# A change to a kernel

A Trainium2 kernel in Tile. Each change is traced through the code before it is run; then its result is given, and at the end why.

## The inputs

From the reference program:

~~~python
D_MODEL = 1024
BATCH = 1
SEQ = 1024
DEPTH = 2
N_A_LAYERS = DEPTH // 2
N_B_LAYERS = DEPTH - N_A_LAYERS
GLA_HEADS = 4
GLA_DK = D_MODEL // 2
GLA_DV = D_MODEL
GLA_HK = GLA_DK // GLA_HEADS
GLA_HV = GLA_DV // GLA_HEADS
GLA_GATE_RANK = 16
GLA_GATE_NORM = 16.0
GLA_CHUNK = 64
DIFF_HEADS = 8
DIFF_HD = D_MODEL // (2 * DIFF_HEADS)
DIFF_VD = 2 * DIFF_HD
DIFF_QK = DIFF_HEADS * 2 * DIFF_HD
DIFF_V = DIFF_HEADS * DIFF_VD
Q_BLOCK = 128
ROPE_THETA = 10000.0
D_FF = 2816
CONV_WIDTH = 3
EPS = 1e-6
kernel_name = 'yoco_gla_diffattn_convffn'
_drawn_inputs = setup_inputs
def setup_inputs(seed: int = 0) -> dict:
    key = jax.random.key(seed)
    ks = jax.random.split(key, 24)
    def nrm(k, shape, scale):
        return jax.random.normal(k, shape, jnp.float32) * scale
    def gain(k, shape):
        return 1.0 + 0.02 * jax.random.normal(k, shape, jnp.float32)
    D = D_MODEL
    return {
        'x': nrm(ks[0], (BATCH, SEQ, D), 1.0),
        'attn_norm_w': gain(ks[1], (DEPTH, D)),
        'ffn_norm_w': gain(ks[2], (DEPTH, D)),
        'gla_w_qkvg': nrm(ks[3], (N_A_LAYERS, D, 2 * GLA_DK + 2 * GLA_DV), D ** -0.5),
        'gla_w_gk1': nrm(ks[4], (N_A_LAYERS, D, GLA_GATE_RANK), D ** -0.5),
        'gla_w_gk2': nrm(ks[5], (N_A_LAYERS, GLA_GATE_RANK, GLA_DK), GLA_GATE_RANK ** -0.5),
        'gla_b_gk': nrm(ks[6], (N_A_LAYERS, GLA_DK), 0.1),
        'gla_onorm_w': gain(ks[7], (N_A_LAYERS, GLA_HV)),
        'gla_w_o': nrm(ks[8], (N_A_LAYERS, GLA_DV, D), GLA_DV ** -0.5),
        'kv_norm_w': gain(ks[9], (D,)),
        'w_kv': nrm(ks[10], (D, DIFF_QK + DIFF_V), D ** -0.5),
        'diff_w_q': nrm(ks[11], (N_B_LAYERS, D, DIFF_QK), D ** -0.5),
        'diff_lambda': nrm(ks[12], (N_B_LAYERS, 4, DIFF_HD), 0.1),
        'diff_subln_w': gain(ks[13], (N_B_LAYERS, DIFF_VD)),
        'diff_w_o': nrm(ks[14], (N_B_LAYERS, DIFF_V, D), DIFF_V ** -0.5),
        'ffn_w_in': nrm(ks[15], (DEPTH, D, 2 * D_FF), D ** -0.5),
        'ffn_conv_w': nrm(ks[16], (DEPTH, CONV_WIDTH, 2 * D_FF), CONV_WIDTH ** -0.5),
        'ffn_conv_b': nrm(ks[17], (DEPTH, 2 * D_FF), 0.02),
        'ffn_w_out': nrm(ks[18], (DEPTH, D_FF, D), D_FF ** -0.5),
        'final_norm_w': gain(ks[19], (D,)),
    }
def setup_inputs(seed=0):
    import zlib
    import numpy as np
    out = dict(_drawn_inputs(seed))
    spreads = {}
    factors = {'ffn_norm_w': 2.716,
     'gla_onorm_w': 3.798,
     'kv_norm_w': 3.954,
     'diff_subln_w': 5.78,
     'final_norm_w': 2.83}
    for name, (base, spread) in spreads.items():
        noise = np.random.default_rng([zlib.crc32(name.encode()), seed]).standard_normal(out[name].shape)
        drawn = base * np.exp(spread * noise) if base else spread * noise
        out[name] = __import__('jax').numpy.asarray(drawn.astype(out[name].dtype))
    for name, factor in factors.items():
        out[name] = (out[name] * factor).astype(out[name].dtype)
    return out
~~~

## The kernel

This version passes the check below. Parts that the changes do not touch are left out, as marked.

~~~python
import math
from collections import deque
from contextlib import ExitStack
import concourse.bass as bass
import concourse.tile as tile
from concourse import mybir
from concourse._compat import with_exitstack
F32 = mybir.dt.float32
F32R = mybir.dt.float32r
BF16 = mybir.dt.bfloat16
AF = mybir.ActivationFunctionType
ALU = mybir.AluOpType
AX = mybir.AxisListType
P = 128
S = 1024
D = 1024
ND = D // P
NB = S // P
HALF = 512
EPS = 1e-6
GH, GK, GV, GR = 4, 128, 256, 16
AH, HD, VD = 8, 64, 128
DFF = 2816
NF = DFF // P
NSLOT = 44
DORD = (0, 4, 1, 5, 2, 6, 3, 7)
T256 = 7
WIN = 4
# ... lines 29 to 35 stand in the diff
LAM_INIT = 0.8 - 0.6 * math.exp(-0.3 * 1)
NEG = -3.0e38
G_ATTN0, G_FFN0, G_FFN1, G_KV, G_ATTN1, G_FINAL = range(6)
@with_exitstack
def trunk(
    ctx: ExitStack,
    tc: tile.TileContext,
    xT: bass.AP,
# ... lines 44 to 50 left out
    w_in: bass.AP,
# ... lines 52 to 64 left out
):
    nc = tc.nc
    PE, ACT, DVE, POOL = nc.tensor, nc.scalar, nc.vector, nc.gpsimd
    const = ctx.enter_context(tc.tile_pool(name="const", bufs=1))
    up = ctx.enter_context(tc.tile_pool(name="up", bufs=NSLOT))
    sm = ctx.enter_context(tc.tile_pool(name="sm", bufs=3))
    pp = ctx.enter_context(tc.tile_pool(name="pp", bufs=8, space=bass.MemoryType.PSUM))
    dram = ctx.enter_context(tc.tile_pool(name="dram", bufs=1, space=bass.MemoryType.DRAM))
    count = [0]
    def uid(s):
        count[0] += 1
        return f"{s}_{count[0]}"
    def U(name, dt=F32):
        return up.tile([P, 1026], dt, tag="u", name=uid(name))[:, 0:1024]
    def rawtile(name):
        return up.tile([P, 1024], F32, tag="raw", name=uid(name), bufs=4)
    def PS(name):
        return pp.tile([P, 512], F32, tag="p", name=uid(name))
    def H(hf):
        return slice(hf * HALF, (hf + 1) * HALF)
    def tt(eng, o, a, b, op):
        eng.tensor_tensor(out=o, in0=a, in1=b, op=op)
    def stt(eng, o, a, s, b, op0, op1):
        eng.scalar_tensor_tensor(out=o, in0=a, scalar=s, in1=b, op0=op0, op1=op1)
    def lo_of(eng, lo, x, hi, scale=1.0):
        stt(eng, lo, x, scale, hi.bitcast(F32), ALU.mult, ALU.subtract)
    ctx.enter_context(tc.manual_schedule(engines={PE.engine, ACT.engine, nc.sync.engine}))
    ACT.preload_act_table_set("natural_log_exp_and_others")
    gains_sb = const.tile([P, 6, ND], F32, name="gains_sb")
    nc.sync.dma_start(gains_sb, gains.rearrange("p (g d) -> p g d", g=6))
    ones = const.tile([P, P], F32, name="ones")
    POOL.memset(ones, 1.0)
    nhalf = const.tile([P, NB], F32, name="nhalf")
    POOL.memset(nhalf, -0.5)
    def gain(g, d):
        return gains_sb[:, g, d:d + 1]
    plan = []
    for c in range(1):
        plan.append((gk1, None))
    for hd in range(GH):
        for j in range(6):
            plan.append((w_gla[hd * 6 + j], None))
# ... lines 107 to 113 stand in the diff
        for j in range(4):
            plan.append((w_v[c * 4 + j], (G_KV, 2 * j, 2)))
    plan_v(0)
    plan_v(1)
    for hh in range(AH):
        plan.append((w_k[hh], (G_KV, 0, 8)))
        plan.append((w_q[hh], (G_ATTN1, 0, 8)))
    for j in range(ND):
# ... lines 122 to 138 stand in the diff
            emit_piece()
# ... lines 140 to 151 stand in the diff
            gi, k0, nk = g
            rv = raw.rearrange("p (k n) -> p k n", k=nk)
            gb = gains_sb[:, gi, k0:k0 + nk].unsqueeze(2).broadcast_to([P, nk, 1024 // nk])
            tt(eng, rv, rv, gb, ALU.mult)
        ACT.activation(hi, raw, AF.Copy)
        if eng is POOL:
            tt(POOL, lo, raw, hi.bitcast(F32), ALU.subtract)
        else:
            lo_of(DVE, lo, raw, hi)
        ready.append((hi, lo))
    def halves(x, name, eng=None):
        t = U(name, F32R)
        ACT.activation(t[:, H(0)], x, AF.Copy)
        if eng is POOL:
            tt(POOL, t[:, H(1)], x, t[:, H(0)].bitcast(F32), ALU.subtract)
# ... lines 167 to 193 stand in the diff
        while len(ready) < n and (pair or loaded or nxt[0] < len(plan)):
            emit_split(eng)
        while nxt[0] < len(plan) and (not loaded if plan[nxt[0]][-1] == "pair" else
                                      len(loaded) + len(ready) < max(n, LOADS)):
            emit_load()
    def take():
        prefetch(1)
        r = ready.popleft()
        prefetch(AHEAD)
        return r
    def proj_half(w, X, hf, ps=None, ks=range(ND)):
        wh, wl = (t.rearrange("p (k n) -> p k n", k=ND) for t in w)
        o = PS("pf") if ps is None else ps
        for k in ks:
            xh, xl = X[k]
            PE.matmul(o, wh[:, k], xh[:, H(hf)], start=(k == 0), stop=False)
            PE.matmul(o, wl[:, k], xh[:, H(hf)], start=False, stop=False)
            PE.matmul(o, wh[:, k], xl[:, H(hf)], start=False, stop=(k == ND - 1))
        return o
    def proj_F(w, X):
        return [proj_half(w, X, hf) for hf in range(2)]
    def rsqrt_small(y, ssq_ps, n, width, eps=None):
        rsqrt_end(y, width, *rsqrt_begin(ssq_ps, n, width, eps))
    def rsqrt_begin(ssq_ps, n, width, eps=None):
        m = sm.tile([P, NB], F32, tag="rs_m", name=uid("rs_m"))[:, 0:width]
        y0 = sm.tile([P, NB], F32, tag="rs_y", name=uid("rs_y"))[:, 0:width]
        if eps is None:
            DVE.tensor_scalar(out=m, in0=ssq_ps, scalar1=1.0 / n, scalar2=EPS, op0=ALU.mult, op1=ALU.add)
        else:
            stt(DVE, m, ssq_ps, 1.0 / n, eps, ALU.mult, ALU.add)
        tt(POOL, y0, m, nhalf[:, 0:width], ALU.pow)
        return m, y0
    def rsqrt_end(y, width, m, y0):
        t = sm.tile([P, NB], F32, tag="rs_t", name=uid("rs_t"))[:, 0:width]
        tt(DVE, t, m, y0, ALU.mult)
        tt(DVE, t, t, y0, ALU.mult)
        DVE.tensor_scalar(out=t, in0=t, scalar1=-0.5, scalar2=1.5, op0=ALU.mult, op1=ALU.add)
        tt(DVE, y, y0, t, ALU.mult)
    def bcast_rows(col8, sl):
        ps = PS("rb")
        for i, b in enumerate(range(sl.start // P, sl.stop // P)):
            PE.matmul(ps[:, i * P:(i + 1) * P], col8[:, b:b + 1].broadcast_to([P, P]), ident, start=True, stop=True)
        return ps
    def split(x, scale=1.0, eng=DVE):
        xh = U("xh", F32R)
        xl = U("xl", F32R)
        ACT.activation(xh, x, AF.Copy, scale=scale)
        if eng is POOL:
            tt(POOL, xl, x, xh.bitcast(F32), ALU.subtract)
        else:
            lo_of(DVE, xl, x, xh, scale)
        return xh, xl
    class Norm:
        pool_adds = ND - 1
        def __init__(self, g=None, want_split=True):
            self.X, self.n, self.g, self.want = [], 0, g, want_split
        def add(self, x):
            d = self.n
            self.n += 1
            if self.want:
                self.X.append(split(x, scale=1.0 if self.g is None else gain(self.g, d)))
            if d == 0:
                self.acc = U("ssq")
                tt(POOL, self.acc, x, x, ALU.mult)
            else:
                sq = U("sq")
                ACT.activation(sq, x, AF.Square)
                tt(POOL if d < self.pool_adds else DVE, self.acc, self.acc, sq, ALU.add)
        def finish1(self):
            st = PS("st")
            for b in range(NB):
                PE.matmul(st[:, b:b + 1], self.acc[:, b * P:(b + 1) * P], ones[:, 0:1], start=True, stop=True)
            self.rtok = sm.tile([P, NB], F32, tag="rtok", name=uid("rtok"), bufs=2)
            rsqrt_small(self.rtok, st[:, 0:NB], D, NB)
        def finish2(self):
# ... lines 269 to 309 stand in the diff
            self.acc = U("ssq")
            self.rtok = sm.tile([P, NB], F32, tag="rtok", name=uid("rtok"), bufs=2)
            self.rbc = U("rbc")
        def add(self, d, sl, x):
            if sl == H(0) and self.hs is not None:
                nc.sync.dma_start(self.hs[d], x)
            a, x = self.acc[:, sl], x[:, sl]
            if sl not in (H(0), H(1)) or sl.start in self.begun:
                sq = U("sq")[:, 0:sl.stop - sl.start]
                ACT.activation(sq, x, AF.Square)
                tt(DVE, a, a, sq, ALU.add)
            else:
                self.begun.add(sl.start)
                ACT.activation(a, x, AF.Square)
            if self.X[d] is None:
                self.X[d] = (U("xh", F32R), U("xl", F32R)) if self.g is None else U("hg")
            t = self.X[d]
            if self.g is None:
                ACT.activation(t[0][:, sl], x, AF.Copy)
                lo_of(DVE, t[1][:, sl], x, t[0][:, sl])
            else:
                ACT.activation(t[:, sl], x, AF.Copy, scale=gain(self.g, d))
        def finish1(self, sl):
            self.begin(sl)
            self.end(sl)
        def begin(self, sl):
            st = PS("st")
            b0, b1 = sl.start // P, sl.stop // P
            for b in range(b0, b1):
                PE.matmul(st[:, b:b + 1], self.acc[:, b * P:(b + 1) * P], ones[:, 0:1], start=True, stop=True)
            self.rs = rsqrt_begin(st[:, b0:b1], D, b1 - b0)
        def end(self, sl):
            b0, b1 = sl.start // P, sl.stop // P
            rsqrt_end(self.rtok[:, b0:b1], b1 - b0, *self.rs)
        def spread(self, sl):
            ps = bcast_rows(self.rtok, sl)[:, 0:sl.stop - sl.start]
            if self.g is None:
                DVE.tensor_copy(self.rbc[:, sl], ps)
# ... lines 348 to 351 left out
        def finish2(self, sl):
            self.spread(sl)
            if self.g is not None:
                for q in range(sl.start, sl.stop, 256):
                    self.write(slice(q, q + 256), range(ND), (2, 5))
# ... lines 357 to 367 left out
    hs = [[dram.tile([P, S], F32, name=f"hs{l}_{d}") for d in range(ND)] for l in range(2)]
    td = [[dram.tile([P, 7, 2, HALF], F32, name=f"td{l}_{j}") for j in range((NF // 2 + 1) // 2)] for l in range(2)]
    nm = Norm(G_ATTN0)
    X = nm.X
# ... lines 372 to 379 left out
        for hf in range(2):
# ... lines 381 to 389 left out
        for hf in range(2):
# ... lines 391 to 412 left out
    class Decay:
        def __init__(self, hd):
            self.hd = hd
# ... lines 416 to 442 left out
    class Head:
        def __init__(self, hd):
            self.hd = hd
            self.V = [U("v"), U("v")]
            self.W = [U("wg"), U("wg")]
            self.og, self.a, self.ssq = {}, {}, {}
            self.st = None
# ... lines 450 to 482 left out
        def vg(self, n):
            if n == 0:
                self.ws = [take() for _ in range(4)]
            ps = PS("vg")
# ... lines 487 to 522 left out
        def outputs(self, n):
# ... lines 524 to 542 left out
            if i == 0:
                self.ssq[j] = sm.tile([P, NB], F32, tag="ossq", name=uid("ossq"), bufs=2)
# ... lines 545 to 567 left out
    def begin(hd):
        hds[hd] = Head(hd)
# ... lines 570 to 574 left out
        for hf in range(2):
# ... lines 576 to 585 left out
    for hd in range(GH):
# ... lines 587 to 593 left out
        for n in range(NB):
# ... lines 595 to 604 left out
    O = []
    def og_load(k):
        t = rawtile("ogr")
        nc.sync.dma_start(t, od[k // 2][:, k % 2])
        O.append(split(t))
    for k in range(OGP):
        after(GH - 1, 12 - OGP + k, og_load, k)
    def run_side(u):
        for f, a in side.pop(u, ()):
            f(*a)
    for hd in range(GH):
        begin(hd)
        for u in range(12):
            if u < 2:
                hds[hd].q(u)
            elif u < 4:
                hds[hd].k(u - 2)
            else:
                hds[hd].vg(u - 4)
# ... lines 624 to 635 stand in the diff
    prev = hds[GH - 1]
    for e in range(2):
        oh, ol = U("oh", F32R), U("ol", F32R)
        for j in range(2):
            src = prev.og[j][:, H(e)]
# ... lines 641 to 660 stand in the diff
        nonlocal AHEAD
        nonlocal LOADS
        F = nm.f
        FS = ("11", "t2", "21", "t3", "t1", "t4", "22")
        up_tiles = {}
# ... lines 666 to 699 stand in the diff
                for t in ut:
                    POOL.memset(t[:, 0:2], 0.0)
                up_tiles[i] = ut
            w = take()
# ... lines 704 to 711 stand in the diff
                PE.matmul(o, wl, xh, start=False, stop=False)
                PE.matmul(o, wh, xl, start=False, stop=(k == ND // 2 - 1))
            return o
        def conv_0(f, ut):
            c = U("c")
            ACT.activation(c, ut[:, 2:2 + S], AF.Identity, scale=cv[:, l, f, 2:3], bias=cv[:, l, f, 3:4])
            return c
        def conv_1(f, ut, c):
            stt(DVE, c, ut[:, 1:1 + S], cv[:, l, f, 1:2], c, ALU.mult, ALU.add)
            stt(DVE, c, ut[:, 0:S], cv[:, l, f, 0:1], c, ALU.mult, ALU.add)
        ca, cg = {}, {}
        def conv_a(i):
# ... lines 724 to 726 left out
        def conv_g0(i):
            cg[i] = conv_0(NF + i, up_tiles[i][1])
            conv_1(NF + i, up_tiles.pop(i)[1], cg[i])
        def conv_g1(i):
            gt = cg.pop(i)
            ACT.activation(gt, gt, AF.Silu)
            a = ca.pop(i)
            tt(DVE, a, a, gt, ALU.mult)
# ... lines 735 to 738 left out
        def spill_m():
            for dst, src in spills:
                nc.sync.dma_start(dst, src.rearrange("p (n t) -> p n t", n=2) if len(dst.shape) == 3 else src)
            spills.clear()
        def mix(i):
            m, a = ca.pop("m"), ca.pop("a")
            b11, b12, b21, b22 = m[:, H(0)], m[:, H(1)], a[:, H(0)], a[:, H(1)]
# ... lines 746 to 748 left out
            tt(POOL, t[:, H(0)], b12, b11, ALU.subtract)
            tt(POOL, t[:, H(1)], b22, t[:, H(0)], ALU.subtract)
# ... lines 751 to 755 left out
        NJ = NF // 2
        CG = (2, 4, 6, 7, 10)
        SRC = (0, 1, 5, 4, 3, 6, 2)
        E, O, lp, rp, rraw, acc, ht = {}, {}, {}, {}, {}, {}, []
        t1, t2 = {}, {}
# ... lines 761 to 768 left out
        def factors(n, j):
# ... lines 770 to 792 left out
            if j % 2 == 1 or j == NJ - 1:
                del rraw[n, j - j % 2]
        def unit(n, j, d, sl=H(0)):
            if (n, d) not in acc:
                acc[n, d] = PS("out")
            o, w, x = acc[n, d][:, sl], lp[n, j], rp[n, j]
            xh, xl = x[:, sl], x[:, HALF + sl.start:HALF + sl.stop]
            wh, wl = w[:, d * P:(d + 1) * P], w[:, HALF + d * P:HALF + (d + 1) * P]
            cut = n == 6 and l == 1
            PE.matmul(o, wh, xh, start=(j == 0 or cut and j == NJ - LASTF), stop=False)
            PE.matmul(o, wl, xh, start=False, stop=False)
            PE.matmul(o, wh, xl, start=False, stop=(j == NJ - 1 or cut and j == NJ - LASTF - 1))
        def gather(n, d, sl=H(0)):
            o = acc.pop((n, d))
            if n < 2:
                t = (t1, t2)[n]
                if d % 2 == 0:
                    t[d // 2] = U("pt")
                ACT.activation(t[d // 2][:, H(d % 2)], o, AF.Copy)
                return
            h11, h12, h21, h22 = (ht[k][:, H(q)] for k in (d, d + 4) for q in range(2))
            if n == 2:
                p1, p7 = t1[d // 2][:, H(d % 2)], t2[d // 2][:, H(d % 2)]
# ... lines 816 to 821 left out
                if d % 2 == 1:
                    del t1[d // 2], t2[d // 2]
            elif n == 3:
                tt(DVE, h12, o, h12, ALU.add)
                tt(DVE, h22, o, h22, ALU.add)
            elif n == 4:
                tt(DVE, h12, o, h12, ALU.add)
            elif n == 5:
                tt(DVE, h21, o, h21, ALU.add)
            else:
# ... lines 832 to 839 stand in the diff
                        load_w(2 * p - 2)
                    if p in (3, 5):
                        load_r(0, p - 3)
                    if p > 4:
                        factors(0, p - 5)
# ... lines 845 to 857 stand in the diff
        steps = [(n, j) for n in range(7) for j in range(NJ)]
        nl, nf_ = 3, 1
        for g_, (n, j) in enumerate(steps):
            if g_ == CG[0]:
                conv_g1(NF - 2)
            if g_ == CG[1]:
                conv_a(NF - 1)
            if g_ == CG[2]:
                conv_g0(NF - 1)
            if g_ == CG[3]:
                conv_g1(NF - 1)
            if g_ == CG[4]:
                spill_m()
# ... lines 871 to 874 left out
            if 19 <= g_ < 19 + ND:
                t = U("h")
                nc.sync.dma_start(t, hs[l][g_ - 19])
                ht.append(t)
            e = 0 if n < 6 else min(max(j - 1, 0), EX)
            while nl < min(g_ + 4 + e, len(steps) - 1):
                nl += 1
                if steps[nl][1] % 2 == 0:
                    load_r(*steps[nl])
            while nf_ < min(g_ + 2 + e, len(steps) - 1):
                nf_ += 1
                factors(*steps[nf_])
            if n == 4 and j == NJ - 1:
                sink = Late(g, hs[1] if l == 0 else None)
            if n == 6:
                AHEAD, LOADS = 2, 3
                if j > 5:
                    prefetch(min(4, j - 5))
                if j >= NJ - LASTF:
                    continue
            for d in range(4):
                unit(n, j, d)
            del lp[n, j], rp[n, j]
# ... lines 898 to 900 left out
            if l == 1 and n == 6 and j == NJ - LASTF - 1:
                for d in range(4):
                    x = ht[d][:, H(0)]
                    tt(DVE, x, acc.pop((n, d)), x, ALU.add)
            if n == 5 and j < ND:
                sink.add(j, H(1), ht[j])
            if n == 5 and j == ND:
                sink.finish1(H(1))
            if n == 5 and j == ND + 2:
                sink.finish2(H(1))
# ... lines 911 to 913 left out
        for sl in parts:
            for d in range(4):
# ... lines 916 to 918 left out
                if sl.start > 0:
                    (sink.begin, sink.end, sink.spread, lambda sl: None)[d](parts[0])
        lp.clear()
        rp.clear()
        if l == 1:
            sink.write(parts[0], range(4), (0, 1))
            sink.begin(parts[1])
            sink.write(parts[0], range(4, 8), ())
            sink.end(parts[1])
# ... lines 928 to 934 stand in the diff
    sub_sb = const.tile([P, 1], F32, name="sub_sb")
    nc.sync.dma_start(sub_sb, subln)
    maskb = const.tile([P, P], BF16, name="maskb")
    identb = const.tile([P, P], BF16, name="identb")
    DVE.tensor_copy(identb, ident)
    mraw = U("mraw")[:, 0:P]
    nc.sync.dma_start(mraw, maskb_t)
    DVE.tensor_copy(maskb, mraw)
    X = nkv.X
    ls = sm.tile([P, 2], F32, tag="ls", name="ls", bufs=1)
    lj = U("lj")[:, 0:2 * HD].rearrange("p (a d) -> p a d", a=2)
    for j in range(2):
        tt(DVE, lj[:, j], lp[:, 2 * j], lp[:, 2 * j + 1], ALU.mult)
    DVE.tensor_reduce(out=ls, in_=lj, axis=AX.X, op=ALU.add)
    le = sm.tile([P, 2], F32, tag="le", name="le", bufs=1)
    ACT.activation(le, ls, AF.Exp)
    nlam = const.tile([P, 1], F32, name="nlam")
    tt(DVE, nlam, le[:, 1:2], le[:, 0:1], ALU.subtract)
    DVE.tensor_scalar(out=nlam, in0=nlam, scalar1=-LAM_INIT, scalar2=None, op0=ALU.add)
    sub_w = const.tile([P, 1], F32, name="sub_w")
    DVE.tensor_scalar(out=sub_w, in0=sub_sb, scalar1=1.0 - LAM_INIT, scalar2=None, op0=ALU.mult)
    vd = [dram.tile([NB, P, 512], F32, name=f"vd{c}") for c in range(2)]
    kd = [dram.tile([P, S], F32, name=f"kd{i}") for i in range(AH)]
    qd = [dram.tile([P, S], F32, name=f"qd{i}") for i in range(AH)]
    def v_block(c, n, ws):
        vp = PS("vp")
        tk = slice(n * P, (n + 1) * P)
        for k in range(ND):
# ... lines 963 to 965 left out
            PE.matmul(vp, xh[:, tk], wh, start=(k == 0), stop=False)
            PE.matmul(vp, xh[:, tk], wl, start=False, stop=False)
            PE.matmul(vp, xl[:, tk], wh, start=False, stop=(k == ND - 1))
        return vp
    def v_out(c, n, vp):
        vt = U("vt")[:, 0:512]
        ACT.activation(vt, vp, AF.Copy, scale=nkv.rtok[:, n:n + 1])
# ... lines 973 to 1009 left out
    def rope_unit(dst, sc, hf, part):
# ... lines 1011 to 1016 left out
        ps = rp["ps"] = proj_half(rp["w"], X, hf, rp["ps"] if part else None, range(4 * part, 4 * part + 4))
# ... lines 1018 to 1031 left out
    class Attn:
        def __init__(self, hh):
            self.KS, self.q, self.qb = [], [], {}
            self.p, self.ah, self.al, self.sp, self.sq = {}, {}, {}, {}, {}
            self.hh, self.raw, self.vraw = hh, deque(), deque()
        def load(self, j):
# ... lines 1038 to 1041 left out
                r = rawtile("st")
                (self.raw if j < 4 else self.vraw).append(r)
            if j < 4:
                src = (qd, kd)[j // 2][self.hh].rearrange("(a c r) s -> c a r s", a=2, c=2)[j % 2]
# ... lines 1046 to 1068 left out
        def begin(self):
            self.osb = U("osb")
            self.ss = sm.tile([P, NB], F32, tag="ss", name=uid("ss"), bufs=2)
            self.s2 = sm.tile([P, NB], F32, tag="s2", name=uid("s2"), bufs=2)
# ... lines 1073 to 1089 left out
        def weights(self, i):
# ... lines 1091 to 1093 left out
            sums = sm.tile([P, 2, 2], F32, tag="sums", name=uid("sums"))
# ... lines 1095 to 1109 left out
        def combine(self, i):
            L = (i + 1) * P
            es, sums = self.p[i]
# ... lines 1113 to 1119 left out
        def clear(self, p):
            nt = (2 * p + 2 + 3) // 4
            self.ah[p] = [U("ah", F32R) for _ in range(nt)]
            self.al[p] = [U("al", F32R) for _ in range(nt)]
            c0 = ((2 * p + 1) % 4) * 256
            for t in (self.ah[p][-1], self.al[p][-1]):
                POOL.memset(t[:, c0:c0 + P].bitcast(F32), 0.0)
        def turn(self, i):
            p, j = divmod(i, 2)
            a = self.p.pop(i)[0][0]
            for t in range((i + 4) // 4):
# ... lines 1131 to 1135 left out
                src = tp[:, 0:nbk * P].rearrange("p (b q) -> p b q", q=P)
# ... lines 1137 to 1140 left out
        def values(self, p):
# ... lines 1142 to 1150 left out
            sq = sm.tile([P, 256], F32, tag="t256", name=uid("osq"), bufs=T256)
# ... lines 1152 to 1154 left out
        def squares(self, p):
            st = PS("sv")
            sq = self.sq.pop(p)
# ... lines 1158 to 1160 left out
        def norm1(self):
            self.ro = sm.tile([P, NB], F32, tag="ro", name=uid("ro"), bufs=2)
            self.rs = rsqrt_begin(self.ss, VD, NB, self.s2)
        def norm2(self):
            rsqrt_end(self.ro, NB, *self.rs)
        def finish(self):
            for hf in range(2):
                stt(DVE, self.osb[:, H(hf)], self.osb[:, H(hf)], sub_w, bcast_rows(self.ro, H(hf)), ALU.mult, ALU.mult)
    osp = [dram.tile([P, S], F32, name=f"osp{i}") for i in range(AH - 2)]
    h, on, wdo = {}, [], {}
    n1 = Wide(G_FFN1, hs[1])
    def residual(d):
        X[d] = None
        t = U("h")
        nc.sync.dma_start(t, hs[1][d])
# ... lines 1176 to 1181 left out
    def o_split():
        on.append(split(osr.popleft(), eng=OE))
    def wo_unit(g, d, hf, ks=range(4)):
        e, j = divmod(d, 4)
        if (g, j) not in wdo:
            wdo[g, j] = take() + ([None] * 4,)
        wh, wl, ops = wdo[g, j]
        u = e * 2 + hf
        if ops[u] is None:
            ops[u] = PS("dwo")
        o = ops[u]
        sl = H(hf)
        for k in ks:
            wd = slice(k * 2 * P + e * P, k * 2 * P + e * P + P)
            a, b = on[4 * g + k]
            PE.matmul(o, wh[:, wd], a[:, sl], start=(k == 0), stop=False)
            PE.matmul(o, wl[:, wd], a[:, sl], start=False, stop=False)
# ... lines 1199 to 1208 stand in the diff
                on[4 * g:4 * g + 4] = [None] * 4
    steps = AH * NB
    OE = POOL
    KQE, OL, OS, RS, WOB, RE = 48, 47, 49, 49, 51, DVE
    AHEAD, LOADS = 1, 2
    heads = {0: Attn(0)}
# ... lines 1215 to 1218 left out
    for j, (f, *args) in enumerate(kq_units(0) + kq_units(1)):
# ... lines 1220 to 1223 left out
    fill = {s: [] for s in range(-2, steps)}
    def spread(units, s0, s1):
        n = s1 - s0 + 1
# ... lines 1227 to 1233 left out
    spread([(residual, d) for d in DORD], RS, RS + 1)
    spread([(o_load, q) for q in (4, 5)], steps - 4, steps - 3)
    spread([(wo_unit, 0, d, hf) for d in DORD for hf in range(2)], WOB, steps - 1)
    for s in range(-2, steps + 5):
        a, i = divmod(s + 2, NB)
        if a < AH:
            hd = heads[a]
            if i == 0:
                hd.begin()
            hd.scores(i)
        b, j = divmod(s - 1, NB)
        if 0 <= s - 1 < steps and j % 2 == 1:
# ... lines 1246 to 1274 left out
        for f, *args in fill.pop(s, ()):
            f(*args)
        if 0 <= s - 2 < steps:
            b, j = divmod(s - 2, NB)
            if j % 2 == 1:
                heads[b].squares(j // 2)
            if j == NB - 1:
                heads[b].norm1()
        if 0 <= s - 3 < steps:
            b, j = divmod(s - 3, NB)
            if j == NB - 1:
                heads[b].norm2()
        if 0 <= s - 4 < steps:
            b, j = divmod(s - 4, NB)
            if j == NB - 1:
                hd = heads.pop(b)
# ... lines 1291 to 1293 left out
                elif b == AH - 2:
                    last = [split(hd.osb, eng=POOL)]
                else:
                    last.append(split(hd.osb))
        if s == steps - 1:
            AHEAD, LOADS, WENG = 2, 3, DVE
# ... lines 1300 to 1315 stand in the diff
    f = {k: np.asarray(v) for k, v in inputs.items()}
    a = {}
    c = np.ascontiguousarray
    a["xT"] = c(f["x"][0].T.reshape(ND, P, S))
    def pd(v):
        return v.reshape(-1, P).T
    a["gains"] = c(np.concatenate([pd(f["attn_norm_w"][0]), pd(f["ffn_norm_w"][0]), pd(f["ffn_norm_w"][1]),
                                   pd(f["kv_norm_w"]), pd(f["attn_norm_w"][1]), pd(f["final_norm_w"])], axis=1))
    def kt(w, k0=0, nk=ND):
        return w.reshape(ND, P, -1)[k0:k0 + nk].transpose(1, 0, 2).reshape(P, -1)
    g1 = f["gla_w_gk1"][0]
    pad = np.zeros((D, P), np.float32)
    for r in (0, 32, 64):
        pad[:, r:r + GR] = g1
    a["gk1"] = c(kt(pad))
    g2 = f["gla_w_gk2"][0]
    pad = np.zeros((P, GH * GK), np.float32)
    for r in (0, 32, 64, 96):
        pad[r:r + GR] = g2
# ... lines 1335 to 1349 left out
    a["w_in"] = c(np.stack([cols(f["ffn_w_in"][l]) for l in range(2)]))
    cw = np.concatenate([f["ffn_conv_w"], f["ffn_conv_b"][:, None]], axis=1)
    a["conv"] = c(cw.reshape(2, 4, 2 * NF, P).transpose(3, 0, 2, 1).reshape(P, -1))
    a["w_out"] = c(f["ffn_w_out"].reshape(2, NF, P, D))
# ... lines 1354 to 1390 left out
~~~

## The check

Each version is built for the chip and then run in the instruction-level simulator with its race detector on. The run must end, and the outputs must be finite and agree with the reference within bounds. A version can fail by a data race, a semaphore race, a deadlock, NaN or inf, wrong values, a read of memory that it has not written, or a refusal by the build. The simulator fills memory that was never written with NaN and refuses most reads of bytes that still belong to an earlier tile. Tile gives a tile its slot at its first write; tiles of one tag take their slots in the order in which the code first writes them, while other ready work may be reordered; a deadlock over slots is found when the kernel is built. The race detector takes semaphore waits and drains, with what follows from them, as order. Queue order serves between TensorE's matmuls and transposes, except in the row-tile case below; on another engine it does not order a compute instruction's write after an earlier compute instruction's read, whatever the distance. It also counts as data races, when nothing orders them, two engines on one PSUM bank and 32-partition quadrant, reads included; two matmuls from different row tiles of one tiling mode into one bank and quadrant; and two Pool instructions in which different Q7 cores both read or both write the same 16 partitions, the cores being counted from each operand's start partition. A wait on an engine's compute instruction covers its earlier compute instructions. Most reads of SBUF or PSUM bytes last written under another tensor's name are refused, padding included.

## Change 1, to the kernel above

~~~diff
--- before.py
+++ after.py
@@ -29,7 +29,7 @@
 LASTF = 4
 EX = 2
 SK = 1
-PF = (3, 3)
+PF = (4, 4)
 CV = (2, 3, 4, 5)
 VGP = 4
 OGP = 4
@@ -107,7 +107,8 @@
     for d in range(ND):
         plan.append((w_go[DORD[d]], None))
     def plan_ffn(l):
-        for i in range(NF):
+        plan.append((*(w_in[l, q * NF + i] for i in range(2) for q in range(2)), "pair"))
+        for i in range(2, NF):
             plan.append((w_in[l, i], w_in[l, NF + i], "pair"))
     plan_ffn(0)
     def plan_v(c):
@@ -122,17 +123,16 @@
         plan.append((w_do[j], None))
     plan_ffn(1)
     loaded, ready = deque(), deque()
-    nxt, pair, first = [0], [], [True]
+    nxt, pair = [0], []
     LOADS, AHEAD, WENG = 3, 2, DVE
     def emit_load():
-        src, *g = plan[nxt[0]]
+        *srcs, g = plan[nxt[0]]
         nxt[0] += 1
-        raw = rawtile("raw")
-        nc.sync.dma_start(raw, src)
-        if g[-1] == "pair":
-            raw = raw, rawtile("raw")
-            nc.sync.dma_start(raw[1], g[0])
-        loaded.append((raw, g[-1]))
+        raws = []
+        for src in srcs:
+            raws.append(rawtile("raw"))
+            nc.sync.dma_start(raws[-1], src)
+        loaded.append((raws, g))
     def emit_split(eng=None):
         eng = eng or WENG
         if pair:
@@ -140,12 +140,12 @@
             return
         if not loaded:
             emit_load()
-        raw, g = loaded.popleft()
+        raws, g = loaded.popleft()
         if g == "pair":
-            pair.append(pieces(*raw, first[0]))
-            first[0] = False
+            pair.append(pieces(*raws) if len(raws) == 2 else pieces_by_form(raws[0:2], raws[2:4]))
             emit_piece()
             return
+        raw, = raws
         hi = U("wh", F32R)
         lo = U("wl", F32R)
         if g is not None:
@@ -167,27 +167,37 @@
         else:
             lo_of(DVE, t[:, H(1)], x, t[:, H(0)])
         return t
-    def pieces(ra, rg, first):
+    def sums(ra, rg):
         tmp = U("wt")
         a11, a12, a21, a22 = ra[:, H(0)], ra[:, H(1)], rg[:, H(0)], rg[:, H(1)]
         s1, s2 = tmp[:, H(0)], tmp[:, H(1)]
         tt(POOL, s1, a21, a22, ALU.add)
         tt(POOL, s2, s1, a11, ALU.subtract)
         tt(POOL, a21, a11, a21, ALU.subtract)
+        return a11, a12, a21, a22, s1, s2
+    def pieces(ra, rg):
+        a11, a12, s3, a22, s1, s2 = sums(ra, rg)
         yield halves(a11, "wp")
-        if first:
-            yield halves(s1, "wp")
-            yield halves(a12, "wp")
         yield halves(s2, "wp")
         tt(POOL, s2, a12, s2, ALU.subtract)
-        if not first:
-            yield halves(a12, "wp")
-        yield halves(a21, "wp")
-        if not first:
-            yield halves(s1, "wp")
+        yield halves(a12, "wp")
+        yield halves(s3, "wp")
+        yield halves(s1, "wp")
         yield halves(a22, "wp")
         pair.clear()
         yield halves(s2, "wp")
+    def pieces_by_form(*raws):
+        xs = [sums(*r) for r in raws]
+        for q in (0, 1):
+            for x in xs:
+                yield halves(x[q], "wp")
+        for a11, a12, s3, a22, s1, s2 in xs:
+            tt(POOL, a12, a12, s2, ALU.subtract)
+        for q in (1, 4, 5, 2, 3):
+            for x in xs:
+                if q == 3 and x is xs[-1]:
+                    pair.clear()
+                yield halves(x[q], "wp")
     def emit_piece():
         ready.append(next(pair[0]))
     def prefetch(n, eng=None):
@@ -269,41 +279,56 @@
             self.rbc = U("rbc")
             for hf in range(2):
                 DVE.tensor_copy(self.rbc[:, H(hf)], bcast_rows(self.rtok, H(hf)))
-    class Wide(Norm):
-        pool_adds = ND - 1
+    class Wide:
         def __init__(self, g, hs):
-            super().__init__(g, False)
-            self.hs, self.xs, self.later = hs, [], None
+            self.g, self.hs, self.x = g, hs, {}
+            self.acc = U("ssq")
+            self.rtok = sm.tile([P, NB], F32, tag="rtok", name=uid("rtok"), bufs=2)
             self.f = {q: [] for q in ("11", "21", "22", "t1", "t2", "t3", "t4")}
-        def add(self, d, x):
-            nc.sync.dma_start(self.hs[d], x)
-            xs = U("xs")
-            ACT.activation(xs, x, AF.Copy, scale=gain(self.g, d))
-            self.f["11" if d < ND // 2 else "21"].append(halves(xs[:, H(0)], "xp"))
-            self.flush()
-            self.later = d, x, xs
-        def flush(self):
-            if self.later is None:
-                return
-            d, x, xs = self.later
-            self.later = None
-            a, b = xs[:, H(0)], xs[:, H(1)]
-            f = self.f
-            if d < ND // 2:
-                tt(DVE, a, b, a, ALU.subtract)
-                f["t1"].append(halves(a, "xp"))
-                self.xs.append(xs)
+        def add(self, d, hf, x):
+            self.x[d] = x
+            a, b = self.acc[:, H(hf)], x[:, H(hf)]
+            nc.sync.dma_start(self.hs[d][:, H(hf)], b)
+            if d == DORD[0]:
+                ACT.activation(a, b, AF.Square)
             else:
-                t1, b12 = (self.xs[0][:, H(hf)] for hf in range(2))
-                tt(DVE, t1, b, t1, ALU.subtract)
-                tt(POOL, b12, b, b12, ALU.subtract)
-                f["t2"].append(halves(t1, "xp"))
-                tt(DVE, a, a, t1, ALU.subtract)
-                f["t3"].append(halves(b12, "xp", POOL))
-                f["t4"].append(halves(a, "xp"))
-                f["22"].append(halves(b, "xp", POOL))
-                self.xs.pop(0)
-            super().add(x)
+                sq = U("sq")[:, 0:HALF]
+                ACT.activation(sq, b, AF.Square)
+                tt(DVE, a, a, sq, ALU.add)
+        def begin(self, hf):
+            st = PS("st")
+            for b in range(4 * hf, 4 * hf + 4):
+                PE.matmul(st[:, b:b + 1], self.acc[:, b * P:(b + 1) * P], ones[:, 0:1], start=True, stop=True)
+            self.rs = rsqrt_begin(st[:, 4 * hf:4 * hf + 4], D, 4)
+        def end(self, hf):
+            rsqrt_end(self.rtok[:, 4 * hf:4 * hf + 4], 4, *self.rs)
+            self.ps = bcast_rows(self.rtok, H(hf))
+        def scaled(self, d, hf):
+            x = self.x[d][:, H(hf)]
+            stt(DVE, x, x, gain(self.g, d), self.ps, ALU.mult, ALU.mult)
+            return x
+        def factor0(self, d):
+            self.f["11" if d < ND // 2 else "21"].append(halves(self.scaled(d, 0), "xp"))
+        def factors1(self):
+            f, n = self.f, ND // 2
+            a1, a2 = ([self.x[q * n + d][:, H(0)] for d in range(n)] for q in range(2))
+            b2 = [self.scaled(n + d, 1) for d in range(n)]
+            for d in range(n):
+                f["22"].append(halves(b2[d], "xp"))
+            b1 = [self.scaled(d, 1) for d in range(n)]
+            for d in range(n):
+                tt(DVE, a1[d], b1[d], a1[d], ALU.subtract)
+                tt(POOL, b1[d], b2[d], b1[d], ALU.subtract)
+                f["t1"].append(halves(a1[d], "xp"))
+            for d in range(n):
+                tt(DVE, a1[d], b2[d], a1[d], ALU.subtract)
+                f["t2"].append(halves(a1[d], "xp"))
+            for d in range(n):
+                f["t3"].append(halves(b1[d], "xp", POOL))
+            for d in range(n):
+                tt(DVE, a2[d], a2[d], a1[d], ALU.subtract)
+                f["t4"].append(halves(a2[d], "xp"))
+            self.x.clear()
     class Late:
         def __init__(self, g, hs):
             self.g, self.hs, self.X, self.begun, self.ps = g, hs, [None] * ND, set(), {}
@@ -624,12 +649,11 @@
             run_side(12 * hd + u)
     del X
     nf = Wide(G_FFN0, hs[0])
-    wos = [take() for _ in range(2)]
-    pss = [[PS("wo"), PS("wo")] for _ in range(2)]
+    wos = [take() for _ in range(4)]
+    pss = [PS("wo") for _ in range(4)]
     for k in range(ND - 2):
-        for d in range(2):
-            for hf in range(2):
-                proj_half(wos[d], O, hf, pss[d][hf], [k])
+        for d in range(4):
+            proj_half(wos[d], O, 0, pss[d], [k])
         run_side(12 * GH + k)
         if k + OGP < ND - 2:
             og_load(k + OGP)
@@ -641,20 +665,30 @@
             ACT.activation(oh[:, H(j)], src, AF.Copy)
             lo_of(DVE, ol[:, H(j)], src, oh[:, H(j)])
         O.append((oh, ol))
-    for d in range(ND):
-        t = U("h")
-        nc.sync.dma_start(t, xT[DORD[d]])
-        if d >= 2:
-            wos.append(take())
-            pss.append([None, None])
-        if d == ND - 1:
-            prefetch(PF[0])
-        for hf in range(2):
-            ps = proj_half(wos[d], O, hf, pss[d][hf], range(ND - 2 if d < 2 else 0, ND))
+    hx = []
+    for hf in range(2):
+        for d in range(ND):
+            if hf == 0:
+                hx.append(U("h"))
+                nc.sync.dma_start(hx[d], xT[DORD[d]])
+                if d >= 4:
+                    wos.append(take())
+            elif d == ND - 1:
+                prefetch(PF[0])
+            t = hx[d]
+            ps = proj_half(wos[d], O, hf, *((pss[d], range(ND - 2, ND)) if hf == 0 and d < 4 else ()))
             tt(DVE, t[:, H(hf)], ps, t[:, H(hf)], ALU.add)
-        wos[d] = None
-        nf.add(DORD[d], t)
-    del O, wos, pss, t
+            nf.add(DORD[d], hf, t)
+            if hf == 1:
+                wos[d] = None
+                if d == 0:
+                    nf.begin(0)
+                elif d == 1:
+                    nf.end(0)
+                elif d < 6:
+                    nf.factor0(d - 2)
+                    nf.factor0(d + 2)
+    del O, wos, pss, t, hx
     cv = const.tile([P, 2, 2 * NF, 4], F32, name="cv")
     nc.sync.dma_start(cv, conv.rearrange("p (l f c) -> p l f c", l=2, c=4))
     def ffn(l, nm, g):
@@ -666,34 +700,40 @@
         def mid(i, n, o):
             ua, ug = up_tiles[i]
             a1, a2, g1, g2 = (t[:, 2 + q * HALF:2 + (q + 1) * HALF] for t in (ua, ug) for q in range(2))
+            if i < 2:
+                if n == 0:
+                    ACT.activation(g1, o, AF.Copy)
+                elif n == 2:
+                    tt(DVE, a1, o, g1, ALU.add)
+                elif n == 6:
+                    ACT.activation(a2, o, AF.Copy)
+                elif n == 4:
+                    ACT.activation(g2, o, AF.Copy)
+                    tt(DVE, a2, o, a2, ALU.add)
+                elif n == 1:
+                    tt(DVE, g1, o, g1, ALU.add)
+                    tt(POOL, a2, a2, g1, ALU.add)
+                elif n == 3:
+                    tt(DVE, g1, o, g1, ALU.add)
+                    tt(POOL, g2, g2, g1, ALU.add)
+                else:
+                    tt(DVE, g1, o, g1, ALU.add)
+                return
             if n == 0:
                 ACT.activation(a1, o, AF.Copy)
-            elif n == 4 and i == 0:
-                ACT.activation(g2, o, AF.Copy)
             elif n == 1:
                 tt(DVE, a2, o, a1, ALU.add)
-                if i == 0:
-                    POOL.tensor_copy(a1, g1)
             elif n == 2:
-                tt(DVE, g1 if i == 0 else a1, o, a1, ALU.add)
+                tt(DVE, a1, o, a1, ALU.add)
             elif n == 3:
                 tt(DVE, g1, o, a2, ALU.add)
-                if i == 0:
-                    tt(DVE, a2, a2, g2, ALU.add)
-                    tt(DVE, g2, g2, g1, ALU.add)
             elif n == 4:
                 tt(DVE, g2, o, g1, ALU.add)
                 tt(DVE, a2, o, a2, ALU.add)
             elif n == 5:
                 tt(DVE, g1, o, g1, ALU.add)
-                if i > 0:
-                    tt(POOL, ug[:, 2:2 + S], ug[:, 2:2 + S], nm.rbc, ALU.mult)
             else:
                 tt(DVE, a2, o, a2, ALU.add)
-                if i == 0:
-                    nm.finish2()
-                    tt(POOL, ug[:, 2:2 + S], ug[:, 2:2 + S], nm.rbc, ALU.mult)
-                tt(POOL, ua[:, 2:2 + S], ua[:, 2:2 + S], nm.rbc, ALU.mult)
         def product(i, n):
             if n == 0:
                 ut = [up.tile([P, 1026], F32, tag="u", name=uid("u")) for _ in range(2)]
@@ -704,8 +744,6 @@
             o = PS("pf")
             fs = F[FS[n]]
             for k in range(ND // 2):
-                if (i, n, k) == (0, 3, SK):
-                    nm.finish1()
                 wh, wl = w[:, k * P:(k + 1) * P], w[:, HALF + k * P:HALF + (k + 1) * P]
                 xh, xl = fs[k][:, H(0)], fs[k][:, H(1)]
                 PE.matmul(o, wh, xh, start=(k == 0), stop=False)
@@ -832,8 +870,15 @@
                 tt(DVE, h11[:, sl], o[:, sl], h11[:, sl], ALU.add)
                 sink.add(d, sl, ht[d])
         AHEAD = WIN
-        for i in range(NF):
-            for p, n in enumerate(range(7) if i else (0, 4, 2, 1, 3, 5, 6)):
+        for k, (n, i) in enumerate((n, i) for n in (0, 2, 6, 4, 1, 3, 5) for i in range(2)):
+            mid(i, n, product(i, n))
+            if k == 0:
+                nm.begin(1)
+            if k == 1:
+                nm.end(1)
+                nm.factors1()
+        for i in range(2, NF):
+            for p, n in enumerate(range(7)):
                 if i == NF - 1:
                     AHEAD, LOADS = min(WIN, 6 - p), 0
                     if p > 0:
@@ -845,13 +890,14 @@
                 mid(i, n, product(i, n))
                 if i == NF - 1:
                     del F[FS[n]]
-                if i == 0 and n == 4:
-                    nm.flush()
-                if i > 0 and p == CV[0]:
+                if i == 2:
+                    (conv_a, conv_g0, conv_g1, conv_a, conv_g0, conv_g1, lambda i: spill_m())[p](p // 3)
+                    continue
+                if p == CV[0]:
                     conv_a(i - 1)
-                if i > 0 and p == CV[1]:
+                if p == CV[1]:
                     conv_g0(i - 1)
-                if 0 < i < NF - 1 and p == CV[2]:
+                if i < NF - 1 and p == CV[2]:
                     conv_g1(i - 1)
                 if p == CV[3]:
                     spill_m()
@@ -928,7 +974,6 @@
             sink.finish2(parts[1])
         return sink
     nkv = ffn(0, nf, None)
-    first[0] = True
     AHEAD = 2
     lp = U("lp")[:, 0:4 * HD].rearrange("p (a d) -> p a d", a=4)
     nc.sync.dma_start(lp, lam_p.rearrange("p (a d) -> p a d", a=4))
@@ -1199,10 +1244,11 @@
             PE.matmul(o, wh[:, wd], b[:, sl], start=False, stop=(k == 3))
         if 3 not in ks:
             return
+        ops[u] = None
         tt(DVE, h[d][:, sl], o, h[d][:, sl], ALU.add)
+        if g == 1:
+            n1.add(d, hf, h[d])
         if hf == 1:
-            if g == 1:
-                n1.add(d, h.pop(d))
             if e == 1:
                 del wdo[g, j]
             if d == ND - 1:
@@ -1300,16 +1346,24 @@
             o_split()
             o_split()
             on.append(last[0])
-        if s >= steps:
-            for hf in range(2):
-                if s < steps + 3:
-                    wo_unit(1, DORD[s - steps], hf, range(3))
+        if steps <= s < steps + 3:
+            for d in DORD[2 * (s - steps):2 * (s - steps) + 2]:
+                wo_unit(1, d, 0, range(3))
     on.append(last[1])
-    for d in DORD:
-        if d == DORD[-1]:
-            prefetch(PF[1])
-        for hf in range(2):
-            wo_unit(1, d, hf, range(3 if d in DORD[:3] else 0, 4))
+    for hf in range(2):
+        for u, d in enumerate(DORD):
+            if hf == 1 and u == ND - 1:
+                prefetch(PF[1])
+            wo_unit(1, d, hf, range(3 if hf == 0 and u < 6 else 0, 4))
+            if hf == 1:
+                if u == 0:
+                    n1.begin(0)
+                elif u == 1:
+                    n1.end(0)
+                elif u < 6:
+                    n1.factor0(u - 2)
+                    n1.factor0(u + 2)
+    h.clear()
     ffn(1, n1, G_FINAL)
 def _layout(inputs):
     import numpy as np
~~~

### Trace

1. The hunks, in order.
- `PF = (4, 4)`: both prefetch depths before the two feed-forwards grow.
- `plan_ffn`: the first entry now carries four sources, `w_in[l, 0]`, `w_in[l, NF]`, `w_in[l, 1]`, `w_in[l, NF+1]`; entries 2 to NF-1 keep two.
- `emit_load` / `emit_split`: one raw tile per source (tag "raw"); four raws go to `pieces_by_form`.
- `sums`, `pieces`, `pieces_by_form`: 14 pieces from the quad, two "wt" tiles of tag "u".
- `Wide`: scales x in place by gain and rtok, per half; new `begin`, `end`, `factor0`, `factors1`; `rbc` is gone.
- Output projections: half 0 for all d, then half 1; eight `hx`, all eight `wos` kept.
- `mid`, `product`, the loop for i = 0, 1 and the convolution timing at i = 2.
- `wo_unit` and the tail: halves split the same way, `n1.add` per half, `h.clear()`.

2. Do the pieces arrive in the order the products take them? `sums` returns (a11, a12, s3, a22, s1, s2). The yields are q = 0, 1, then `a12 - s2` in place, then q = 1, 4, 5, 2, 3, each for both raws. The loop takes n = 0, 2, 6, 4, 1, 3, 5, each for i = 0, 1. In `pieces`, n = 0..6 are a11, s2, a12, s3, s1, a22, a12-s2. So the new order needs a11, a12, a12-s2, s1, s2, s3, a22, and the yields give exactly that.

3. Does `mid` give the same sums for i < 2? For i >= 2: a1 = P0+P2, a2 = P0+P1+P4+P6, g1 = P0+P1+P3+P5, g2 = P0+P1+P3+P4. The new branch: n=0 g1=P0; n=2 a1=P2+P0; n=6 a2=P6; n=4 g2=P4, a2=P4+P6; n=1 g1=P0+P1, a2 += g1; n=3 g1 += P3, g2 += g1; n=5 g1 += P5. All four agree. At n=4 ScalarE and VectorE both read `o`; Tile's bank tracking orders two engines on one bank of a tensor.

4. Are the factors right? t1 = x12 - x11, t3 = x22 - x12, t2 = x22 - t1, t4 = x21 - t2, as in the removed `flush`. `factor0(d - 2)` and `factor0(d + 2)` for d = 2..5 cover 0..7. `scaled` reads one PSUM tensor (`self.ps`) and one SBUF tensor, legal on VectorE. Columns of `st` read in `begin` are those just written. Values hold.

5. U slots, first projection, end of half 0: O 16, wos 16, `hx` 8, ssq 1, which is 41; two "wt" and two pieces bring 45 against `NSLOT = 44`. Does the second piece block? Its slot can come from `wos[0]`, whose last readers are the half-1 d=0 matmuls. Those need only PE order and PSUM banks drained by VectorE, so this squeeze alone resolves.

6. Raw slots: `rawtile` has `bufs=4`. The quad takes all four. When is the next raw written? `prefetch` loads when `not loaded` and the next plan entry is "pair". Once `emit_split` pops the quad into `pair`, `loaded` is empty, so the second `while` at once emits the load of entry i = 2: two more raws with none of the quad's slots free. Before the change a popped pair held 2 and the next load 2, in all 4; now it is 4 + 2 = 6.

7. When do quad raws free? `raws[0]` holds a11 and a12. Its last reader is the second q=1 yield for x0, after a11, a11', a12, a12': the fifth piece. `raws[2]` follows at the sixth; `raws[1]` and `raws[3]` hold s3 and a22 and last longer. So the i = 2 load waits for the fifth piece's ScalarE and VectorE reads.

8. Run by hand for the first projection, with `LOADS, AHEAD = 3, 2` as set in the printed code.
- take 4: ready holds w_go 5 and 6, loaded holds 7.
- take 5: 7 is split, ready 6, 7, loaded empty, so the quad is loaded (four DMAs).
- take 6: pops 6, ready [7] is below 2, so the quad is popped and piece 1 emitted; loaded is empty, so the i = 2 DMAs are issued on `nc.sync`.
- d = 7: `nc.sync.dma_start(hx[7], xT[DORD[7]])` follows on the same queue.

9. Can the sync queue pass over the stalled load? `tc.manual_schedule(engines={PE.engine, ACT.engine, nc.sync.engine})` keeps sync, PE and ACT in code order. So the load of `hx[7]` sits behind the i = 2 raw load. Take 7 emits piece 2 only. On ACT, `activation(sq, b, AF.Square)` for d = 7, half 0 comes next and needs `hx[7]` plus its product. Piece 5 is emitted only in the `ffn` takes: `prefetch(PF[0])` reaches 4 pieces. Thus ACT waits on Square(d=7), that on `hx[7]`, that on the sync queue, that on a raw slot, and that on piece 5, later on ACT. The cycle closes.

10. Is it sensitive to a changed AHEAD in unseen lines? With AHEAD = 1 the quad is popped at take 7, after `hx[7]` is issued. The i = 2 load then stands ahead of `nc.sync.dma_start(self.hs[d][:, H(hf)], b)` for d = 7. `factor0(7)` rewrites that half in place and must wait for that DMA's read; its `halves` on ACT precede piece 5. The cycle remains. A larger AHEAD would have to pull five pieces or more before that point, and six for the second raw; nothing printed does so.

11. The second feed-forward: take of (1, 2) leaves ready [(1, 3)] with AHEAD = 2, so the quad is popped there and the i = 2 load is issued before the half-0 `n1.add` DMAs, whose halves are scaled in place before piece 5. The same cycle waits there.

12. Weighing: arithmetic, piece order, PSUM use and U slots close. The raw slots do not: six tiles are wanted from four while the queue that must wait also carries loads and stores that the release depends on. It holds on every schedule, since all three queues concerned are in code order, and the build's slot check should meet it first. The forecast is a deadlock over the "raw" slots.

Verdict before the run: it deadlocks (chance of passing: 5 in 100).

### Result

The version deadlocked.

~~~text
DeadlockException: Deadlock detected!
Tile raw_572_3095 (needed by I-3096, InstDMACopy from kernel.py::134) is waiting for a slot of tag 'raw' of pool 'up' (bufs=4); all of that tag's slots are held by raw_562_3044, raw_563_3046, raw_564_3048, raw_565_3050.
If the tiles on a line above must be live at the same time, raise bufs= for their tag or give some of them another tag.
  line 1440, in kernel: with tile.TileContext(nc) as tc:
~~~

## Trying a fix

Steps 6 to 9 found it: raw_562_3044, raw_563_3046, raw_564_3048 and raw_565_3050 are the quad, and I-3096 is the early i = 2 load into raw_572_3095. `prefetch` must hold that load back until the quad's last piece is emitted; other pairs keep their early load.

~~~diff
--- before.py
+++ after.py
@@ -204,5 +204,6 @@
         while len(ready) < n and (pair or loaded or nxt[0] < len(plan)):
             emit_split(eng)
-        while nxt[0] < len(plan) and (not loaded if plan[nxt[0]][-1] == "pair" else
+        while nxt[0] < len(plan) and (not loaded and not (pair and len(plan[nxt[0] - 1]) > 3)
+                                      if plan[nxt[0]][-1] == "pair" else
                                       len(loaded) + len(ready) < max(n, LOADS)):
             emit_load()
~~~

With the quad in `pair`, its plan entry has length 5, so no raw load enters the sync queue until piece 14 is emitted, after `hx[7]` and the `hs` stores in both feed-forwards. Two-source pairs still fit 2 + 2. The main risk is a hidden shortage among the 44 U slots: factors1 adds twenty tiles beside eight x tiles, four up tiles and two wt tiles, though products already fed can release pieces. Left-out lines add uncertainty. Chance of passing: 72 in 100.

The patched version passed the check.

The run confirms that the build finds slots for all raw and U tiles; it does not confirm every link of the cycle, and the patched version was not run on a chip. The patch cures the fault, with more order than needed: `raws[0]` and `raws[2]` have their last readers at pieces five and six, yet the load waits for piece fourteen. The "must" of the try is too strict: for these two slots it is enough that piece six is emitted before the load. One condition covers both feed-forwards.

## Why change 1 failed

Tiles of one tag need a slot each until their last readers are done, and a load waiting for a slot holds back everything behind it in a queue kept in code order. The last readers of the tiles whose slots the load takes may therefore not depend on later entries of that queue. Here `bufs=4`, `tc.manual_schedule` and the order of `emit_load` and `emit_piece` decide it. The earlier kernel was protected by two sources per pair: 2 + 2 = 4.

On a chip. The build stops while the instructions are being ordered, so no program exists and nothing reaches a chip.

The trace in hindsight. Steps 6 to 9 decided it, and the uids agree with step 8: one `pf`, one `sq` and one `h` stand between the quad's load and its first pieces, then two `wt` and one `wp` before the stalled raw.

The `AHEAD` value, doubted in step 10 because lines are left out, is not settled by this count: with 1 or 3 the quad is also popped one take after its load, and the same uids follow at d = 7 or d = 5. Step 9's remaining links past the slot wait are not in the message. Step 11's second instance was not reported by the failing build; the patched version guards it by the same condition. Step 5's squeeze on the "u" slots did not stop the build of the patched version.

To carry over. When one entry of a prefetched load list takes more tiles of a tag than before, add the next entry's tiles to those still held. If the sum exceeds `bufs=`, check that the last uses of the tiles whose slots the next load takes do not depend on anything behind that load in an in-order queue.
